# A change to a kernel

A Trainium2 kernel in Tile. Each change is traced through the code before it is run; then its result is given, and at the end why.

## The inputs

From the reference program:

~~~python
D_MODEL = 1024
BATCH = 1
SEQ = 512
DEPTH = 1
NSA_HEADS = 16
NSA_KV_GROUPS = 2
NSA_HEADS_PER_GROUP = NSA_HEADS // NSA_KV_GROUPS
NSA_HEAD_DIM = 64
CMP_BLOCK = 32
CMP_STRIDE = 16
CMP_HIDDEN = 256
SLC_BLOCK = 64
SLC_TOPN = 16
WINDOW = 512
Q_BLOCK = 128
ROPE_THETA = 500000.0
ROPE_DIM = NSA_HEAD_DIM // 4
FORCED_SCORE = 1.0e4
RET_HEADS = 8
RET_KEY_DIM = 64
RET_VAL_DIM = 128
RET_CHUNK = 128
RET_ROPE_THETA = 10000.0
D_FF = 2816
EPS = 1e-6
GN_EPS = 1e-5
NEG_INF = -1e30
NSA_Q_W = NSA_HEADS * NSA_HEAD_DIM
NSA_KV_W = NSA_KV_GROUPS * NSA_HEAD_DIM
NSA_GATE_W = 3 * NSA_HEADS
RET_QK_W = RET_HEADS * RET_KEY_DIM
RET_V_W = RET_HEADS * RET_VAL_DIM
IN_WIDTHS = (NSA_Q_W, NSA_KV_W, NSA_KV_W, NSA_KV_W, NSA_KV_W, NSA_KV_W, NSA_KV_W,
             NSA_GATE_W, RET_QK_W, RET_QK_W, RET_V_W, RET_V_W, 2 * D_MODEL)
D_IN = sum(IN_WIDTHS)
CHUNK = 64
SB_HEADS = 8
SB_HEAD_DIM = 64
SB_WIDTH = SB_HEADS * SB_HEAD_DIM
DA_HEADS = 4
DA_HEAD_DIM = 64
N_SUB = 3
NEG = -1e30
def setup_inputs(seed=0):
    out = dict(first_inputs(seed))
    for name, value in second_inputs(seed + 1).items():
        if name != "x":
            out[name + "_2"] = value
    return out
def setup_inputs(seed=0):
    import zlib
    import numpy as np
    out = dict(_drawn_inputs(seed))
    spreads = {}
    factors = {'ffn1_norm': 5.087,
     'mix_norm': 3.817,
     'cmp_pos_emb': 15.469,
     'ret_gn_gain': 22.806,
     'ffn2_norm': 19.424,
     'final_norm': 7.937,
     'b_ada_2': 3.785,
     'da_lambda_q1_2': 64.0,
     'da_lambda_k1_2': 64.0,
     'da_subln_2': 19.064,
     'norm_pre_2': 4.032,
     'norm_post_2': 4.082,
     'da_lambda_q2_2': 8.0,
     'da_lambda_k2_2': 7.623}
    for name, (base, spread) in spreads.items():
        noise = np.random.default_rng([zlib.crc32(name.encode()), seed]).standard_normal(out[name].shape)
        drawn = base * np.exp(spread * noise) if base else spread * noise
        out[name] = __import__('jax').numpy.asarray(drawn.astype(out[name].dtype))
    for name, factor in factors.items():
        out[name] = (out[name] * factor).astype(out[name].dtype)
    return out
~~~

## The kernel

This version passes the check below. Parts that the changes do not touch are left out, as marked.

~~~python
import math
from contextlib import ExitStack
from itertools import chain, islice
import numpy as np
import concourse.bass as bass
import concourse.tile as tile
from concourse import mybir
F32 = mybir.dt.float32
F32R = mybir.dt.float32r
AF = mybir.ActivationFunctionType
ALU = mybir.AluOpType
AX = mybir.AxisListType.X
P = 128
S = 512
D = 1024
KD = D // P
NT = S // P
FT = 22
CHUNKS = ((0, 8), (8, 8), (16, 6))
NEG = -1e30
# ... lines 21 to 26 stand in the diff
GATES = (0, 2, 1, 2, 1, 3, 1, 4)
BANKS = {"mm": 2, "S": 2, "T": 2, "o": 2}
LAMBDA_INIT = 0.8 - 0.6 * math.exp(0.0)
VC = {}
_n = 0
for _name, _w in (("ffn1_norm", 8), ("mix_norm", 8), ("gn", 8), ("ffn2_norm", 8), ("final_norm", 8),
                  ("c", 8), ("b_ada", 72), ("npre", 24), ("npost", 24), ("subln", 1),
                  ("lam", 4), ("pos", 16)):
    VC[_name] = _n
    _n += _w
NVEC = _n
SWAP8 = [i + 8 if i < 8 else i - 8 if i < 16 else i for i in range(32)]
SWAP16 = [(i + 16) % 32 for i in range(32)]
def drain(gen):
    for _ in gen:
        pass
def then(gen, f, *args):
    yield from gen
    f(*args)
    yield
class Emit:
    def __init__(self, ctx, tc, ins, out, dbg=None, stop=None):
        self.ctx, self.tc, self.nc, self.a, self.out = ctx, tc, tc.nc, ins, out
        self.dbg, self.stop = dbg or {}, stop
        e = ctx.enter_context
        self.const = e(tc.tile_pool(name="const", bufs=1))
        self.w = e(tc.tile_pool(name="w", bufs=1))
        self.hp = e(tc.tile_pool(name="hp", bufs=1))
        self.dram = e(tc.tile_pool(name="dram", bufs=1, space=bass.MemoryType.DRAM))
        self.psum = e(tc.tile_pool(name="psum", bufs=1, space=bass.MemoryType.PSUM))
    def sbuf(self, name):
        return self.tc.tile_pool(name=name, bufs=1)
    def bank(self, tag="mm", shape=(P, S), name="ps"):
        return self.psum.tile(list(shape), F32, tag=tag, name=name, bufs=BANKS[tag])
    def dump(self, name, t):
# ... lines 62 to 67 left out
    def constants(self):
# ... lines 69 to 74 left out
        self.eps, self.gneps, self.one = c[:, 0:1], c[:, 1:2], c[:, 2:3]
# ... lines 76 to 86 left out
        self.cols = self.const.tile([P, 7, KD], F32, tag="cols", name="cols")
    def v(self, name, i=0, n=1):
        return self.vec[:, VC[name] + i:VC[name] + i + n]
    def split(self, hi, lo, src):
        self.nc.scalar.copy(hi, src)
        self.nc.vector.tensor_sub(lo, src, hi.bitcast(F32))
    def slab(self, src, n=D, keep=None):
        raw = self.w.tile([P, D], F32, tag="wr", name="wr", bufs=4)
        self.nc.sync.dma_start(raw[:, :n], src.rearrange("p k c -> p (k c)") if len(src.shape) == 3 else src)
        if keep is None:
            hi = self.w.tile([P, D], F32R, tag="wh", name="wh", bufs=3)[:, :n]
            lo = self.w.tile([P, D], F32R, tag="wl", name="wl", bufs=3)[:, :n]
        else:
            hi, lo = keep
        self.split(hi, lo, raw[:, :n])
        return hi, lo
    def mm3(self, ps, wl, hs, cols=FULL, m=P, kmajor=False, out0=0):
        n, (c0, c1) = len(hs), cols
        passes = ((0, 0), (1, 0), (0, 1))
        seq = [(a, b, i) for i in range(n) for a, b in passes] if kmajor else \
            [(a, b, i) for a, b in passes for i in range(n)]
        for k, (a, b, i) in enumerate(seq):
            self.nc.tensor.matmul(ps[:m, c0 - out0:c1 - out0], wl[a][:, i * m:(i + 1) * m], hs[i][b][:, c0:c1],
                                  start=k == 0, stop=k == 3 * n - 1)
    def block_units(self, src, hs, box, n=D, m=P):
        ps, w = self.bank("mm"), self.slab(src, n)
        k = 0
        for a, b in ((0, 0), (1, 0), (0, 1)):
            for i in range(KD):
                self.nc.tensor.matmul(ps[:m], w[a][:, i * m:(i + 1) * m], hs[i][b], start=k == 0, stop=k == 23)
                k += 1
                if k % UNIT == 0 and k < 24:
                    yield
        box.append(ps)
    def block(self, src, hs, tag="mm"):
# ... lines 122 to 133 stand in the diff
        first = key not in accs
        if first:
            accs[key] = self.nrm.tile([P, 256], F32, tag="sqa", name="sqa", bufs=2)[:, :n]
        sq = accs[key] if first else self.nrm.tile([P, 256], F32, tag="sq", name="sq", bufs=2)[:, :n]
        self.nc.scalar.activation(sq, src, AF.Square, scale=scale)
        if not first:
            self.nc.vector.tensor_add(accs[key], accs[key], sq)
    def mean(self, accs, key):
        a = accs[key]
        ps = self.bank("o", name="ms")[:, :a.shape[-1]]
        self.nc.tensor.matmul(ps, self.ones_d, a, start=True, stop=True)
        return ps
# ... lines 146 to 153 stand in the diff
        r = pool.tile([P, S], F32, tag="gr", name="gr", bufs=1)
        nc.scalar.activation(r, src, AF.Square)
        yield
        ps = self.bank("o", name="ms")
        nc.tensor.matmul(ps, self.ones_p, r, start=True, stop=True)
        nc.scalar.activation(r, ps, AF.Ln, bias=eps)
        nc.scalar.activation(r, r, AF.Exp, scale=-0.5)
        return r
    def new_h(self):
        return [(self.hp.tile([P, S], F32R, tag="h", name="hh", bufs=16),
                 self.hp.tile([P, S], F32R, tag="h", name="hl", bufs=16)) for _ in range(KD)]
    def put_h(self, h, c, src, col, r, shift=None):
        nc = self.nc
        t = self.nrm.tile([P, 256], F32, tag="nt", name="nt", bufs=2)[:, :c[1] - c[0]]
        nc.vector.scalar_tensor_tensor(t, src, col, r, op0=ALU.mult, op1=ALU.mult)
        hi, lo = h[0][:, c[0]:c[1]], h[1][:, c[0]:c[1]]
        if shift is None:
            self.split(hi, lo, t)
# ... lines 172 to 178 stand in the diff
            s = pool.tile([P, S], F32, tag="silu", name="silu", bufs=2)
            nc.scalar.activation(s, pg, AF.Silu)
            nc.vector.tensor_mul(s, s, pu)
            hl = (pool.tile([P, S], F32R, tag="act", name="ah", bufs=18),
                  pool.tile([P, S], F32R, tag="act", name="al", bufs=18))
            self.split(*hl, s)
            acts[f] = hl
# ... lines 186 to 199 stand in the diff
            for f in range(max(f0, done), f0 + nf):
                act(f, self.block(a[wg][f], hs), self.block(a[wu][f], hs, "S"))
                if filler:
                    filler(pool, f)
            hl = [acts[f] for f in range(f0, f0 + nf)]
            n = nf * P
            if c < len(CHUNKS) - 1:
                for ob in range(KD):
                    ps = self.bank("mm" if ob % 2 else "S")
                    self.mm3(ps, self.slab(a[wd][ob][:, f0:f0 + nf, :], n), hl, kmajor=True)
                    down(ob, ps, FULL, c)
            else:
                ws = []
                for ob in range(KD):
# ... lines 214 to 222 stand in the diff
                take(ob, ps, cols)
            finish(cols)
    def tiles(self, pool, tag, n=KD):
        return [pool.tile([P, S], F32, tag=tag, name=tag, bufs=n) for _ in range(n)]
    def next_norm1(self, xs, gname, after=None):
        h, accs = self.new_h(), {}
        def take(ob, ps, cols):
            x = xs[ob][:, cols[0]:cols[1]]
            self.nc.vector.scalar_tensor_tensor(x, ps, 0.5, x, op0=ALU.mult, op1=ALU.add)
            self.acc(accs, cols, x)
        def finish(cols):
            r = self.root(self.mean(accs, cols))
            for d in range(KD):
                x = xs[d][:, cols[0]:cols[1]]
                self.put_h(h[d], cols, x, self.v(gname, d), r)
                if after:
                    after(d, cols)
        return h, take, finish
    def next_final(self, xs):
        nc = self.nc
        h, accs = self.new_h(), {}
        def take(ob, ps, cols):
            x = xs[ob][:, cols[0]:cols[1]]
            nc.vector.scalar_tensor_tensor(x, ps, 0.5, x, op0=ALU.mult, op1=ALU.add)
            self.acc(accs, (cols, 0), x)
            self.acc(accs, (cols, 1), x, self.v("final_norm", ob))
        def finish(cols):
            n = cols[1] - cols[0]
            r1 = self.root(self.mean(accs, (cols, 0)))
            m2 = self.mean(accs, (cols, 1))
            t = self.nrm.tile([P, 256], F32, tag="nt", name="nt", bufs=2)[:, :n]
            nc.vector.tensor_mul(t, m2, r1)
            nc.vector.tensor_mul(t, t, r1)
            r2 = self.root(t)
            nc.vector.tensor_mul(r2, r2, r1)
            for d in range(KD):
                self.put_h(h[d], cols, xs[d][:, cols[0]:cols[1]], self.cols[:, 6, d:d + 1], r2,
                           self.shift[:, 0, d:d + 1])
            for d in range(KD):
                x = xs[d][:, cols[0]:cols[1]]
                nc.vector.scalar_tensor_tensor(x, x, self.v("final_norm", d), r1, op0=ALU.mult, op1=ALU.mult)
        return h, take, finish
    def next_post(self, xs, ys, i, nxt, evac, out=None):
        nc = self.nc
        h, accs = (None if nxt is None else self.new_h()), {}
        def take(ob, ps, cols):
            y = ys[ob][:, cols[0]:cols[1]]
            evac(y, ps)
            self.acc(accs, (cols, 0), y)
        def finish(cols):
            r = self.root(self.mean(accs, (cols, 0)))
            for d in range(KD):
                x, y = xs[d][:, cols[0]:cols[1]], ys[d][:, cols[0]:cols[1]]
                nc.vector.scalar_tensor_tensor(y, y, self.post[:, i, d:d + 1], r, op0=ALU.mult, op1=ALU.mult)
                nc.vector.tensor_add(x, x, y)
                if nxt is None:
# ... lines 279 to 281 left out
            if nxt is None:
                return
            r = self.root(self.mean(accs, (cols, 1)))
            for d in range(KD):
                self.put_h(h[d], cols, xs[d][:, cols[0]:cols[1]], self.pre[:, nxt, d:d + 1], r,
                           self.shift[:, nxt, d:d + 1])
        return h, take, finish
    def vnat_units(self, src, hs, box):
        banks = [self.bank("mm", (P, 2, 256), "pv") for _ in range(2)]
        w = [self.slab(src[kh]) for kh in range(2)]
        for i in range(NT):
            n = 0
            for a, b in ((0, 0), (0, 1), (1, 0)):
                for k in range(KD):
                    self.nc.tensor.matmul(banks[i // 2][:, i % 2, :], hs[k][a][:, i * P:(i + 1) * P],
# ... lines 297 to 301 left out
        box.append(banks)
    def vsplit(self, pool, banks, tag, bufs):
        hi = pool.tile([P, NT, 256], F32R, tag=tag, name=tag + "h", bufs=bufs)
        lo = pool.tile([P, NT, 256], F32R, tag=tag, name=tag + "l", bufs=bufs)
        for b in range(2):
            self.split(hi[:, 2 * b:2 * b + 2, :], lo[:, 2 * b:2 * b + 2, :], banks[b])
        return hi, lo
    def vpairs(self, pool, banks, tag):
        t = pool.tile([P, NT, 4, 2, 64], F32R, tag=tag, name=tag, bufs=1)
        for b in range(2):
            v = t[:, 2 * b:2 * b + 2]
            self.split(v[:, :, :, 0], v[:, :, :, 1], banks[b].rearrange("p i (g c) -> p i g c", c=64))
# ... lines 314 to 323 left out
    def stack_k(self, pool, src, tag, bufs, heads=(0, 1)):
# ... lines 325 to 342 left out
    def evac(self, pool, ps, scale=1.0, tag="ev", bufs=2):
        t = pool.tile([P, S], F32, tag=tag, name=tag, bufs=bufs)
        self.nc.scalar.mul(t, ps, scale)
        return t
    def tri(self, pool, tag, bufs, dt=F32):
        a = pool.tile([P, 1280], dt, tag=tag, name=tag, bufs=bufs)
        return [a[:, OFFQ[i]:OFFQ[i] + P * (i + 1)] for i in range(NT)]
    def tri_t(self, pool, tag, bufs, dt=F32R):
        a = pool.tile([P, 1280], dt, tag=tag, name=tag, bufs=bufs)
        return [a[:, OFFK[j]:OFFK[j] + S - P * j] for j in range(NT)], a
    def transposes(self, pool, pv, js, tag):
# ... lines 354 to 357 left out
        for j in js:
            n = S - j * P
            ps = self.bank("T", name="pT")
# ... lines 361 to 370 left out
    def pv_block(self, o, vhl, col, m, pt, j, first=True, last=True):
        for k, (a, b) in enumerate(((0, 0), (0, 1), (1, 0))):
            self.nc.tensor.matmul(o[:m, j * P:S], vhl[a][:, j, col:col + m], pt[b],
                                  start=first and j + k == 0, stop=last and j + k == NT + 1)
    def pv_pairs(self, o, v, g, pt, j, first=True, last=True):
        for k in range(2):
            self.nc.tensor.matmul(o[:, j * P:S], v[:, j, g].rearrange("p a c -> p (a c)"), pt[k],
                                  start=first and j + k == 0, stop=last and j + k == NT)
# ... lines 379 to 382 left out
    def softmax_block(self, pool, i, q, kh, kl, mask, den, pv):
        nc = self.nc
        n = P * (i + 1)
        ps = self.bank("S", name="pS")
# ... lines 387 to 389 left out
        nc.vector.tensor_tensor_reduce(out=pv[i], in0=ps[:, :n], in1=mask[:, 384 - P * i:512],
                                       op0=ALU.add, op1=ALU.min, scale=-1.0, scalar=3e38, accum_out=mx)
        nc.scalar.activation(pv[i], pv[i], AF.Exp, bias=mx, scale=-1.0, accum_out=den[:, i:i + 1])
    def scores_t(self, j, k, q, bank="S"):
        n = S - j * P
        ps = self.bank(bank, name="pS")
# ... lines 396 to 399 left out
    def compress(self, pool, src, w1, box):
# ... lines 401 to 416 left out
        ps = self.bank("o", name="pc")
# ... lines 418 to 423 left out
                                     w[b][:, t * 256:(t + 1) * 256], start=k == 0, stop=k == 47)
                    k += 1
            yield
        hid = pool.tile([64, 256], F32, tag="hid", name="hid", bufs=1)
        th = pool.tile([64, 256], F32, tag="th", name="th", bufs=1)
        nc.scalar.copy(hid, ps[:64, :256])
        nc.vector.tensor_mul(th, hid, hid)
        nc.vector.tensor_scalar(th, th, 0.044715, 1.0, op0=ALU.mult, op1=ALU.add)
        nc.vector.tensor_mul(th, th, hid)
        nc.scalar.activation(th, th, AF.Tanh, scale=math.sqrt(2.0 / math.pi))
        nc.vector.scalar_tensor_tensor(hid, th, 1.0, hid, op0=ALU.add, op1=ALU.mult)
        yield
        yield
        pt = self.bank("T", name="pT")
        for i in range(2):
            nc.tensor.transpose(pt[:, i * 64:(i + 1) * 64], hid[:, i * P:(i + 1) * P], self.ident[:64, :64])
        box.append(pt)
    def nsa_consts(self, pool):
        nc, a = self.nc, self.a
        N = self.N = {}
        for nm, shape in (("rope_c", [S]), ("rope_s", [S]), ("mask", [S]), ("cmask", [2, NT, 32])):
            N[nm] = pool.tile([P] + shape, F32, tag=nm, name=nm)
            nc.sync.dma_start(N[nm], a[nm])
        for nm in ("kch", "kcl"):
            N[nm] = pool.tile([P, 2, 96], F32R, tag=nm, name=nm)
            nc.vector.memset(N[nm].bitcast(F32), 0.0)
        N["vc"] = pool.tile([P, 4, 2, 64], F32R, tag="vc", name="vc")
        N["gs"] = pool.tile([P, NT, 48], F32, tag="gs", name="gs")
    def nsa_kv(self, pool, ip, hs):
        nc, a, N = self.nc, self.a, self.N
        rcs = ip.tile([P, 2, 64], F32, tag="rcs", name="rcs")
        nc.sync.dma_start(rcs, a["rope_cmp"])
        self.pos2 = ip.tile([P, 2, 16], F32, tag="pos2", name="pos2")
        nc.sync.dma_start(self.pos2, a["pos2"])
        w2 = ip.tile([P, 2, P], F32, tag="w2", name="w2", bufs=1)
# ... lines 459 to 465 stand in the diff
        for nm, b in (("slc", 2), ("win", 3)):
            t = self.evac(ip, self.block(a["w_kv"][b], hs), bufs=3)
            N[nm] = pool.tile([P, S], F32, tag="kraw", name="kraw", bufs=2)
            self.rope(ip, t, N["rope_c"], N["rope_s"], SWAP8, N[nm])
        yield from ck
        pk = box.pop()
        cv = self.compress(ip, vc_t, "cmp_v_w1", box)
        next(cv)
        ht = ip.tile([P, 2, 64], F32, tag="ht", name="ht", bufs=1)
        nc.scalar.mul(ht, pk[:, :P].rearrange("p (k n) -> p k n", k=2), 0.5)
        yield
        ps = self.bank("o", name="pc")
        for i in range(2):
            nc.tensor.matmul(ps[:, :64], w2[:, i, :], ht[:, i, :], start=i == 0, stop=i == 1)
        kc0 = ip.tile([P, 64], F32, tag="kc0", name="kc0", bufs=1)
        nc.scalar.copy(kc0, ps[:, :64])
        self.rope(ip, kc0, rcs[:, 0, :], rcs[:, 1, :], SWAP8, kc0)
        self.split(N["kch"][:, :, 32:64], N["kcl"][:, :, 32:64], kc0.rearrange("p (g n) -> p g n", g=2))
        yield from cv
        pt = box.pop()
        hv = ip.tile([P, 2, 2, 2, 2, 2, 32], F32, tag="hv", name="hv", bufs=1)
        nc.gpsimd.memset(hv, 0.0)
        ptv = pt[:, :P].rearrange("p (k g n) -> p k g n", k=2, g=2)
        for e in range(2):
            for r in range(2):
                nc.scalar.mul(hv[:, :, :, e, r, e, :], ptv, 0.5)
        yield
        ps = self.bank("o", name="pc")
        for g in range(2):
            for e in range(2):
                o = ps[:, (2 * g + e) * 64:(2 * g + e + 1) * 64]
                for i in range(2):
                    nc.tensor.matmul(o, hv[:, i, g, e].rearrange("p r h n -> p (r h n)"), w2v[:, i, :],
                                     start=i == 0, stop=i == 1, skip_group_check=True)
        self.split(N["vc"][:, :, 0], N["vc"][:, :, 1], ps[:, :256].rearrange("p (g c) -> p g c", c=64))
    def nsa_gates(self, ip, hs):
# ... lines 502 to 504 left out
        gt = ip.tile([48, S], F32, tag="gat", name="gat", bufs=1)
        nc.scalar.activation(gt, box.pop()[:48], AF.Tanh, scale=0.5)
        yield
        pt = self.bank("T", name="pT")
# ... lines 509 to 517 left out
    def nsa_q(self, pool, hs, p):
        N, box = self.N, []
        yield from self.block_units(self.a["w_q"][p], hs, box)
        q0 = self.evac(pool, box.pop(), 0.125)
# ... lines 522 to 524 left out
    def nsa_cmp(self, pool, p):
# ... lines 526 to 528 left out
        ps = self.bank("S", name="pS")
# ... lines 530 to 538 left out
        pt = self.bank("T", name="pT")
# ... lines 540 to 548 left out
        nc.scalar.activation(pc, pc, AF.Exp)
# ... lines 550 to 553 left out
        nc.vector.reciprocal(st[:, 1], st[:, 1])
# ... lines 555 to 558 left out
        pt = self.bank("T", name="pT")
# ... lines 560 to 566 left out
    def nsa_scores(self, pool, h, box):
# ... lines 568 to 570 left out
        for br, nm in enumerate(("slc", "win")):
# ... lines 572 to 578 left out
            nc.vector.reciprocal(den, den)
# ... lines 580 to 584 left out
    def nsa_values(self, pool, h, pvs, ao):
        N = self.N
# ... lines 587 to 589 left out
        o = self.bank("o", name="po")
        self.nc.tensor.matmul(o, N["vc"][:, 2 * g + e].rearrange("p a c -> p (a c)"), N["pct"],
                              start=True, stop=False)
        for br, js in ((0, (2, 3)), (1, (0, 1)), (1, (2, 3)), (None, None)):
# ... lines 594 to 596 left out
            if br is not None:
# ... lines 598 to 600 left out
    def nsa_stream(self, pool, base, put):
        N = self.N
# ... lines 603 to 627 left out
    def ret_proj(self, pool, hs, t):
# ... lines 629 to 635 left out
        q0 = self.evac(pool, box.pop())
# ... lines 637 to 640 left out
        k0 = self.evac(pool, box.pop())
# ... lines 642 to 645 left out
        banks = box.pop()
        vf = pool.tile([P, NT, 2, P], F32, tag="vf", name="vf", bufs=1)
        st = pool.tile([P, NT, 2], F32, tag="rst", name="rst", bufs=2)
        for b in range(2):
            nc.scalar.copy(vf[:, 2 * b:2 * b + 2].rearrange("p i e c -> p i (e c)"), banks[b])
# ... lines 651 to 659 left out
    def ret_gate(self, pool, hs, h):
# ... lines 661 to 664 left out
        nc.scalar.activation(tg, pg, AF.Tanh, scale=0.5)
# ... lines 666 to 668 left out
    def ret_head(self, pool, h, put):
# ... lines 670 to 672 left out
        for j in range(NT):
            hl = self.pt_tile(pool, "rp", 2, S - j * P)
            self.split(*hl, self.scores_t(j, k, q))
            for part in hl:
                d = part[:, 0:P]
                nc.gpsimd.tensor_mul(d, d.bitcast(F32), self.causal)
            if j == 0:
                o = self.bank("o", name="po")
# ... lines 681 to 683 left out
            prev = hl
# ... lines 685 to 694 left out
    def gate(self, pool, dst, wg, ob, hs, bufs=2):
        box = []
        yield from self.block_units(self.a[wg][ob], hs, box)
        t = pool.tile([P, S], F32, tag="gt", name="gt", bufs=bufs)
        self.nc.scalar.activation(t, box.pop(), AF.Tanh, scale=0.5)
        self.nc.sync.dma_start(dst[ob], t)
        yield
    def merge(self, pool, name, na, nb, src_a, src_b, wa, wb, ga, gb, fused=False):
        nc, a = self.nc, self.a
        mids = []
        n_in = 2 * (na + nb)
        def sp(ip, n, src):
            out = []
            for i in range(n):
                t = src(ip, i)
                hl = (ip.tile([P, S], F32R, tag="in", name="inh", bufs=n_in),
                      ip.tile([P, S], F32R, tag="in", name="inl", bufs=n_in))
                self.split(*hl, t)
                out.append(hl)
            return out
        with self.sbuf(name + "i") as ip:
            def gated(w, hl, g, ob, bank):
                t = ip.tile([P, S], F32, tag="mt", name="mt", bufs=3)
                nc.sync.dma_start(t, g[ob])
                ps = self.bank(bank)
                self.mm3(ps, w, hl, kmajor=True)
                nc.vector.scalar_tensor_tensor(t, t, 1.0, ps, op0=ALU.add, op1=ALU.mult)
                return t
            ah, bh = sp(ip, na, src_a), sp(ip, nb, src_b)
            for ob in range(KD):
                w1 = self.slab(a[wa][ob])
                if fused:
                    n = na * P
                    w1, w2 = (w1[0][:, :n], w1[1][:, :n]), (w1[0][:, n:], w1[1][:, n:])
                ta = gated(w1, ah, ga, ob, "mm")
                if not fused:
                    w2 = self.slab(a[wb][ob])
                tb = gated(w2, bh, gb, ob, "S")
                nc.vector.tensor_add(ta, ta, tb)
                hl = (pool.tile([P, S], F32R, tag="mid", name="midh", bufs=2 * KD),
                      pool.tile([P, S], F32R, tag="mid", name="midl", bufs=2 * KD))
# ... lines 736 to 742 stand in the diff
                keep = None
# ... lines 744 to 750 stand in the diff
        def put_a(p, t):
            nc.sync.dma_start(da[p], t)
        def put_r(h, t):
            nc.sync.dma_start(dr[h], t)
        with self.sbuf("mx1") as pool:
            gates = chain.from_iterable(self.gate(pool, d, w, ob, hs) for ob in range(KD)
                                        for d, w in ((ga, "w_gma"), (gr, "w_gmr")))
            self.causal = pool.tile([P, P], F32, tag="causal", name="causal")
            nc.sync.dma_start(self.causal, a["causal"])
            self.nsa_consts(pool)
            with self.sbuf("mx1i") as ip:
                fill = chain(self.nsa_v(pool, hs), self.nsa_gates(ip, hs), self.nsa_q(pool, hs, 0))
                for _ in self.nsa_kv(pool, ip, hs):
                    next(fill, None)
                drain(fill)
            with self.sbuf("mx1w") as wp:
                att = self.nsa_stream(wp, pool, put_a)
                for p in range(8):
                    q = self.nsa_q(pool, hs, p + 1) if p < 7 else ()
                    own = islice(gates, 4 * GATES[p])
                    if p % 2 == 0:
                        fill, ret = chain(q, self.ret_proj(pool, hs, p // 2), own), iter(())
                    else:
                        fill = chain(self.ret_gate(pool, hs, p - 1), q, self.ret_gate(pool, hs, p), own)
                        ret = chain(self.ret_head(pool, p - 1, put_r), self.ret_head(pool, p, put_r))
                    for s in range(24):
                        next(att)
                        next(fill, None)
                        if s % 3:
                            next(ret, None)
                    drain(fill)
                    drain(ret)
                for _ in att:
                    next(gates, None)
                drain(gates)
        return da, dr, ga, gr
    def ada(self, pool, n):
# ... lines 788 to 796 left out
        for b in range(2):
            ps = self.bank("S", (P, NT, P), "pa")
# ... lines 799 to 803 left out
    def ada_cols(self):
        nc = self.nc
        m = self.mod.rearrange("p (i k d) -> p i k d", i=3, k=3)
        self.pre, self.post = self.cols[:, 0:3], self.cols[:, 3:6]
        nc.vector.scalar_tensor_tensor(self.pre, m[:, :, 1], 1.0,
# ... lines 809 to 813 left out
        nc.vector.tensor_mul(self.cols[:, 6], self.pre[:, 0], self.v("final_norm", 0, 8))
        self.shift = m[:, :, 0]
    def stick_consts(self, pool):
        nc = self.nc
        N = self.N = {}
# ... lines 819 to 826 left out
    def sb_qk(self, pool, hs, t, pre=None):
        a, N, box = self.a, self.N, []
        if pre:
            box.append(pre[0])
        else:
            yield from self.block_units(a["w_qa_2"][t], hs, box)
        qq = self.stack_q(pool, self.evac(pool, box.pop(), 0.125), "sq", 4)
        yield
        if pre:
            box.append(pre[1])
        else:
            yield from self.block_units(a["w_ka_2"][t], hs, box)
        kk = self.stack_k(pool, self.evac(pool, box.pop()), "sk", 4)
# ... lines 840 to 850 left out
    def sb_scores(self, pool, h):
# ... lines 852 to 860 left out
        nc.scalar.activation(sp, sp, AF.Exp)
        nc.scalar.activation(sp, sp, AF.Ln, bias=self.one)
# ... lines 863 to 870 left out
    def sb_sums(self, pool, h):
        nc, N = self.nc, self.N
        zt, z, sph, spl = N["z", h]
        for b in range(NT):
            n = S - b * P
            ps = self.bank("T", name="pS")
            k, last = 0, 2 * (NT - b) - 1
            for j in range(b, NT):
                for part in (sph, spl):
                    nc.tensor.matmul(ps[:, (j - b) * P:n], N["tri"] if j == b else N["one"], part[j],
                                     start=k == 0, stop=k == last)
# ... lines 882 to 886 left out
        nc.scalar.activation(z, z, AF.Exp)
        (wh, h1), (wl, l1) = self.tri_t(pool, "swh", 1), self.tri_t(pool, "swl", 1)
        self.split(h1, l1, z)
        N["w", h] = wh, wl
        yield
    def sb_values(self, h, ya):
        wh, wl = self.N["w", h]
        o = self.bank("o", name="po")
        for j in range(NT):
            self.pv_pairs(o, self.N["sv", h // 4], h % 4, (wh[j], wl[j]), j)
# ... lines 897 to 916 left out
    def diff_consts(self, pool):
# ... lines 918 to 921 left out
        ps = self.bank("o", name="pl")
        nc.tensor.matmul(ps[:, :2], self.ones, lm[:, 0:2], start=True, stop=True)
        nc.scalar.activation(lm[:, 0:2], ps[:, :2], AF.Exp)
# ... lines 925 to 927 left out
    def da_qk(self, pool, hs, t):
        a, N, box = self.a, self.N, []
        yield from self.block_units(a["w_qd_2"][t], hs, box)
        qq = self.stack_q(pool, self.evac(pool, box.pop(), 0.125), "dq", 2)
        yield
        yield from self.block_units(a["w_kd_2"][t], hs, box)
        kk = self.stack_k(pool, self.evac(pool, box.pop()), "dk", 4)
        N["da", t] = qq, kk
        yield
    def da_head(self, pool, t, put):
        nc, lm, N = self.nc, self.lm, self.N
        bias = pool.tile([P, S], F32, tag="bias", name="bias", bufs=1)
        nc.sync.dma_start(bias, self.a["da_bias"][t])
# ... lines 941 to 943 left out
        for c in range(2):
            pvs.append(self.tri(pool, "p", 2))
            for i in range(NT):
                self.softmax_block(pool, i, qq[c], *kk[c], bias, den[:, c], pvs[c])
                if i % 2:
                    yield
        nc.vector.reciprocal(den, den)
        nc.vector.tensor_scalar(den[:, 1], den[:, 1], lm[:, 2:3], None, op0=ALU.mult)
        for i in range(NT):
            nc.vector.tensor_scalar(pvs[0][i], pvs[0][i], den[:, 0, i:i + 1], None, op0=ALU.mult)
            nc.vector.scalar_tensor_tensor(pvs[0][i], pvs[1][i], den[:, 1, i:i + 1], pvs[0][i],
                                           op0=ALU.mult, op1=ALU.add)
        yield
        pt = self.transposes(pool, pvs[0], (0, 1), "pt")
        yield
        o = self.bank("o", name="po")
        v, m = N["dv", t // 2], (t % 2) * P
        for j in pt:
            self.pv_block(o, v, m, P, pt[j], j)
        pt = self.transposes(pool, pvs[0], (2, 3), "pt")
        yield
        for j in pt:
            self.pv_block(o, v, m, P, pt[j], j)
        of = pool.tile([P, S], F32, tag="of", name="of", bufs=1)
        nc.scalar.copy(of, o)
        yield
        r = yield from self.root_of(pool, of, self.eps)
        nc.vector.scalar_tensor_tensor(of, of, lm[:, 3:4], r, op0=ALU.mult, op1=ALU.mult)
        put(t, of)
        yield
    def mixer2(self, hs):
        nc, a = self.nc, self.a
        da, dr = (self.dram.tile([4, P, S], F32, tag="y" + n, name="y" + n) for n in "ad")
        ga, gd = (self.dram.tile([KD, P, S], F32, tag="e" + n, name="e" + n) for n in "ad")
        with self.sbuf("mx2") as pool:
            self.stick_consts(pool)
# ... lines 980 to 986 stand in the diff
            def dv(t):
                return self.v_group(pool, hs, a["w_vd_2"][t], ("dv", t))
            def sq(t):
                return self.sb_qk(pool, hs, t)
            def dq(t):
                return self.da_qk(pool, hs, t)
            def g(n):
                return islice(gates, 4 * n)
            plan = [(dq(0), sv(0)), (sq(1), dv(0)), (dq(1), g(2)), (sq(2), g(2)), (dq(2), g(1)),
                    (sq(3), sv(1), dv(1)), (dq(3), g(1)), (g(4),), (g(4),), (g(2),)]
            sb = self.sb_stream(pool, lambda t, y: nc.sync.dma_start(da[t], y))
            dd = iter(())
            for r in range(10):
                units = [8, 8, 8, 8, 8, 8, 8, 8, 8, 8][r]
                fill = chain(*plan[r])
                if r % 2 == 1 and r < 9:
                    drain(dd)
                    dd = self.da_head(pool, r // 2, lambda t, y: nc.sync.dma_start(dr[t], y))
                for s in range(7):
                    next(sb)
                    next(fill, None)
                    if s in (1, 2, 4, 6, 5):
                        next(dd, None)
                    next(fill, None)
                    if s < 2 or r == 5:
                        next(fill, None)
                drain(fill)
            drain(sb)
            drain(dd)
            drain(gates)
        return da, dr, ga, gd
    def reload(self, d):
        def src(ip, i):
            t = ip.tile([P, S], F32, tag="back", name="back", bufs=2)
            self.nc.sync.dma_start(t, d[i])
            return t
        return src
    def emit_out(self, ts):
        for i in range(KD):
            self.nc.sync.dma_start(self.out[i], ts[i])
    def run(self):
        nc, a = self.nc, self.a
        with self.sbuf("x1") as xp:
            self.nrm = xp
            xs = self.tiles(xp, "x")
            for c in HALVES:
                for i in range(KD):
                    nc.sync.dma_start(xs[i][:, c[0]:c[1]], a["x"][i][:, c[0]:c[1]])
            self.constants()
            h0, accs = self.new_h(), {}
            for c in HALVES:
                for d in range(KD):
                    self.acc(accs, c, xs[d][:, c[0]:c[1]])
                r = self.root(self.mean(accs, c))
                for d in range(KD):
                    self.put_h(h0[d], c, xs[d][:, c[0]:c[1]], self.v("ffn1_norm", d), r)
            dx = self.dram.tile([KD, P, S], F32, tag="dx", name="dx")
            def spill(d, c):
                nc.sync.dma_start(dx[d][:, c[0]:c[1]], xs[d][:, c[0]:c[1]])
# ... lines 1046 to 1052 stand in the diff
            for i in range(KD):
                nc.sync.dma_start(xs[i], dx[i])
            with self.sbuf("n1") as self.nrm:
                with self.sbuf("m1") as pool:
# ... lines 1057 to 1063 stand in the diff
                            self.ada(pool, f // 2)
                        if f == 18:
                            self.ada_cols()
# ... lines 1067 to 1075 stand in the diff
                    mids = self.merge(pool, "m2", 4, 4, self.reload(da), self.reload(dr),
# ... lines 1077 to 1091 stand in the diff
        def down(ob, ps, cols, c):
            if c == 0:
                nc.scalar.copy(ys[ob], ps)
            elif cols == FULL:
                nc.vector.tensor_add(ys[ob], ys[ob], ps)
            else:
# ... lines 1098 to 1104 stand in the diff
    if cols is not None:
        w = w[:, cols]
    k, n = w.shape
    return np.ascontiguousarray(w.reshape(k // P, P, n // P, P).transpose(2, 1, 0, 3))
def pack_nat(w):
    w = np.asarray(w)
    n = w.shape[1] // 256
    return np.ascontiguousarray(
        w.reshape(2, 4, P, n, 256).transpose(3, 0, 2, 1, 4).reshape(n, 2, P, 1024))
def cols(v):
    return np.asarray(v).reshape(-1, P).T
def pad_col(v):
    v = np.asarray(v).reshape(-1)
    out = np.zeros((P, 1), v.dtype)
    out[:v.size, 0] = v
    return out
def rope_tables(pos, rot, theta):
    half = rot // 2
    fr = np.float32(theta) ** (-(np.arange(half, dtype=np.float32) * np.float32(2.0) / np.float32(rot)))
    ang = (np.asarray(pos, np.float32)[:, None] * fr[None, :].astype(np.float32)).astype(np.float32)
    return np.cos(ang.astype(np.float64)), np.sin(ang.astype(np.float64))
def shape_constants():
    out = {}
    out["ident"] = np.eye(P, dtype=np.float32)
    def nsa(pos):
        c, s = rope_tables(pos, 16, 500000.0)
        ct = np.ones((64, len(pos)))
        st = np.zeros((64, len(pos)))
        ct[0:8], ct[8:16] = c.T, c.T
        st[0:8], st[8:16] = -s.T, s.T
        return np.tile(ct, (2, 1)).astype(np.float32), np.tile(st, (2, 1)).astype(np.float32)
    out["rope_c"], out["rope_s"] = nsa(np.arange(S))
    c, s = nsa(np.tile(np.arange(32) * 16 + 31, 2))
    out["rope_cmp"] = np.stack([c, s], 1)
    kk = np.arange(S) - 384
# ... lines 1140 to 1154 left out
    ct, st = c[:, f].T, np.where(d < 32, -1.0, 1.0)[:, None] * s[:, f].T
# ... lines 1156 to 1166 left out
def layout(i):
    g = {k: np.asarray(v) for k, v in i.items()}
    out = shape_constants()
    out["x"] = np.ascontiguousarray(g["x"][0].T.reshape(KD, P, S))
# ... lines 1171 to 1177 left out
    for k in (1, 2):
        for n in ("gate", "up", "down"):
            out[f"ffn{k}_w_{n}"] = pack(g[f"ffn{k}_w_{n}"][0])
# ... lines 1181 to 1184 left out
    out["w_kv"] = pack(np.concatenate([kc, vc, ks, kw], 1))
# ... lines 1186 to 1201 left out
    out["w_out"] = pack(g["w_out"][0])
    out["w_ada"] = np.ascontiguousarray(g["w_ada_2"][0].reshape(KD, P, 9, D).transpose(2, 0, 1, 3))
    for k in (1, 2):
        for n in ("gate", "up", "down"):
            out[f"ffn{k}_w_{n}_2"] = pack(g[f"ffn{k}_w_{n}_2"][0])
# ... lines 1207 to 1209 left out
    out["w_qa_2"], out["w_ka_2"], out["w_va_2"] = pack(qa), pack(ka), pack_nat(va)
# ... lines 1211 to 1213 left out
    out["w_out_2"] = pack(g["w_out_2"][0])
    return out
def kernel(**inputs):
# ... lines 1217 to 1227 left out
    return np.ascontiguousarray(got.reshape(D, S).T)[None]
~~~

## The check

Each version is built for the chip and then run in the instruction-level simulator with its race detector on. The run must end, and the outputs must be finite and agree with the reference within bounds. A version can fail by a data race, a semaphore race, a deadlock, NaN or inf, wrong values, a read of memory that it has not written, or a refusal by the build. The simulator fills memory that was never written with NaN and refuses most reads of bytes that still belong to an earlier tile. Tile gives a tile its slot at its first write; tiles of one tag take their slots in the order in which the code first writes them, while other ready work may be reordered; a deadlock over slots is found when the kernel is built.

## Change 1, to the kernel above

~~~diff
--- before.py
+++ after.py
@@ -21,6 +21,9 @@
 BIG = 1e30
 FULL = (0, S)
 HALVES = ((0, 256), (256, 512))
+THIRDS = ((0, 256), (256, 384), (384, 512))
+CUTS = {"x": HALVES, "mx1": HALVES, "f2": HALVES, "fb1": HALVES, "mx2": THIRDS, "fb2": THIRDS, "end": THIRDS}
+SPLIT = {"x": 1, "f2": 3, "fb1": 3, "fb2": 3}
 OFFQ = (0, 128, 384, 768)
 OFFK = (0, 512, 896, 1152)
 UNIT = 6
@@ -122,12 +125,12 @@
         ps = self.bank(tag)
         self.mm3(ps, self.slab(src), hs)
         return ps
-    def blocks_by_halves(self, srcs, hs, keep=None):
+    def blocks_by_pieces(self, srcs, hs, cuts, keep=None):
         w = [self.slab(s, keep=keep[i] if keep and i < len(keep) else None) for i, s in enumerate(srcs)]
-        banks = [self.bank("mm" if i < 2 else "S") for i in range(len(srcs))]
-        for c in HALVES:
+        banks = [self.bank(("mm", "S", "T")[i // 2]) for i in range(len(srcs))]
+        for c in cuts:
             for ps, wl in zip(banks, w):
-                self.mm3(ps, wl, hs, cols=c)
+                self.mm3(ps, wl, hs, cols=c, kmajor=True)
         return banks
     def acc(self, accs, key, src, scale=1.0):
         n = src.shape[-1]
@@ -146,8 +149,8 @@
     def root(self, ps, eps=None):
         n = ps.shape[-1]
         r = self.nrm.tile([P, 256], F32, tag="rstd", name="rstd", bufs=3)[:, :n]
-        self.nc.scalar.activation(r, ps, AF.Ln, bias=self.eps if eps is None else eps)
-        self.nc.scalar.activation(r, r, AF.Exp, scale=-0.5)
+        self.nc.scalar.activation(r, ps, AF.Sqrt, bias=self.eps if eps is None else eps)
+        self.nc.vector.reciprocal(r, r)
         return r
     def root_of(self, pool, src, eps):
         nc = self.nc
@@ -172,7 +175,7 @@
         else:
             nc.scalar.activation(hi, t, AF.Identity, bias=shift)
             nc.vector.scalar_tensor_tensor(lo, t, shift, hi.bitcast(F32), op0=ALU.add, op1=ALU.subtract)
-    def ffn(self, pool, hs, wg, wu, wd, down, finish, filler=None, nsplit=1):
+    def ffn(self, pool, hs, wg, wu, wd, down, finish, first, last, filler=None):
         nc, a = self.nc, self.a
         acts = {}
         def act(f, pg, pu):
@@ -186,14 +189,15 @@
         def kept(n):
             t = pool.tile([P, 3072], F32R, tag="wk", name="wk", bufs=4)
             return [t[:, i * n:(i + 1) * n] for i in range(3072 // n)]
-        done = 0
+        nsplit, done = SPLIT[first], 0
         for c, (f0, nf) in enumerate(CHUNKS):
             if c == 0:
                 keep = None
                 if nsplit > 1:
                     parts = kept(D) + kept(D)
                     keep = [(parts[2 * i], parts[2 * i + 1]) for i in range(3)]
-                banks = self.blocks_by_halves([a[w][f] for f in range(nsplit) for w in (wg, wu)], hs, keep)
+                banks = self.blocks_by_pieces([a[w][f] for f in range(nsplit) for w in (wg, wu)], hs,
+                                              CUTS[first], keep)
                 for f in range(nsplit):
                     act(f, banks[2 * f], banks[2 * f + 1])
                 done = nsplit
@@ -214,9 +218,9 @@
                     if ob % 2 == 0:
                         parts = kept(n)
                     ws.append(self.slab(a[wd][ob][:, f0:f0 + nf, :], n, parts[2 * (ob % 2):2 * (ob % 2) + 2]))
-                self.last_products(ws, hl, lambda ob, ps, cols: down(ob, ps, cols, c), finish)
-    def last_products(self, ws, hl, take, finish):
-        for cols in HALVES:
+                self.last_products(ws, hl, lambda ob, ps, cols: down(ob, ps, cols, c), finish, CUTS[last])
+    def last_products(self, ws, hl, take, finish, cuts):
+        for cols in cuts:
             for ob in range(KD):
                 ps = self.bank("mm" if ob % 2 else "S")[:, :cols[1] - cols[0]]
                 self.mm3(ps, ws[ob], hl, cols=cols, kmajor=True, out0=cols[0])
@@ -459,7 +463,8 @@
         nc.sync.dma_start(w2, a["cmp_k_w2"])
         w2v = ip.tile([P, 2, 64], F32, tag="w2v", name="w2v", bufs=1)
         nc.sync.dma_start(w2v, a["cmp_v_w2"])
-        kc_t, vc_t = (self.evac(ip, b, bufs=3) for b in self.blocks_by_halves([a["w_kv"][0], a["w_kv"][1]], hs))
+        kc_t, vc_t = (self.evac(ip, b, bufs=3) for b in self.blocks_by_pieces([a["w_kv"][0], a["w_kv"][1]], hs,
+                                                                            CUTS["mx1"]))
         box = []
         ck = self.compress(ip, kc_t, "cmp_k_w1", box)
         next(ck)
@@ -736,7 +741,7 @@
                 self.split(*hl, ta)
                 mids.append(hl)
         return mids
-    def out_products(self, name, wout, mids, take, finish):
+    def out_products(self, name, wout, mids, take, finish, last):
         with self.sbuf(name) as pool:
             ws = []
             for ob in range(KD):
@@ -744,7 +749,7 @@
                 if ob < KD - 1:
                     keep = [pool.tile([P, D], F32R, tag="wo", name="wo", bufs=2 * KD - 2) for _ in range(2)]
                 ws.append(self.slab(self.a[wout][ob], keep=keep))
-            self.last_products(ws, mids, take, finish)
+            self.last_products(ws, mids, take, finish, CUTS[last])
     def mixer1(self, hs):
         nc, a = self.nc, self.a
         da, dr, ga, gr = (self.dram.tile([KD, P, S], F32, tag="d" + n, name="d" + n) for n in ("a", "r", "ga", "gr"))
@@ -980,7 +985,7 @@
             self.diff_consts(pool)
             gates = chain.from_iterable(self.gate(pool, d, w, ob, hs, 1) for ob in range(KD)
                                         for d, w in ((ga, "w_ga_2"), (gd, "w_gd_2")))
-            pre = self.blocks_by_halves([a["w_qa_2"][0], a["w_ka_2"][0]], hs)
+            pre = self.blocks_by_pieces([a["w_qa_2"][0], a["w_ka_2"][0]], hs, CUTS["mx2"])
             drain(self.sb_qk(pool, hs, 0, pre))
             def sv(t):
                 return self.v_group(pool, hs, a["w_va_2"][t], ("sv", t))
@@ -1046,7 +1051,7 @@
             h1, take, finish = self.next_norm1(xs, "mix_norm", spill)
             with self.sbuf("f1") as pool:
                 self.ffn(pool, h0, "ffn1_w_gate", "ffn1_w_up", "ffn1_w_down",
-                         lambda ob, ps, cols, c: self.down1(xs, take, ob, ps, cols, c), finish)
+                         lambda ob, ps, cols, c: self.down1(xs, take, ob, ps, cols, c), finish, "x", "mx1")
         da, dr, ga, gr = self.mixer1(h1)
         with self.sbuf("x2") as xp:
             xs = self.tiles(xp, "x")
@@ -1057,7 +1062,7 @@
                     mids = self.merge(pool, "m1", 8, 8, self.reload(da), self.reload(dr),
                                       "w_branch_nsa", "w_branch_ret", ga, gr)
                     h2, take, finish = self.next_norm1(xs, "ffn2_norm")
-                    self.out_products("m1o", "w_out", mids, take, finish)
+                    self.out_products("m1o", "w_out", mids, take, finish, "f2")
                 with self.sbuf("f2") as pool:
                     def filler(pool, f):
                         if f % 2 == 1 and f < 18:
@@ -1067,9 +1072,10 @@
                     self.shift = self.mod.rearrange("p (i k d) -> p i k d", i=3, k=3)[:, :, 0]
                     h3, take3, finish3 = self.next_final(xs)
                     self.ffn(pool, h2, "ffn2_w_gate", "ffn2_w_up", "ffn2_w_down",
-                             lambda ob, ps, cols, c: self.down1(xs, take3, ob, ps, cols, c), finish3, filler)
+                             lambda ob, ps, cols, c: self.down1(xs, take3, ob, ps, cols, c), finish3,
+                             "f2", "fb1", filler)
                 with self.sbuf("y1") as yp:
-                    h4 = self.ffn_ada(yp, xs, h3, 0, 1, 1)
+                    h4 = self.ffn_ada(yp, xs, h3, 0, 1, 1, "fb1", "mx2")
             da, dr, ga, gr = self.mixer2(h4)
             with self.sbuf("n2") as self.nrm:
                 with self.sbuf("m2") as pool:
@@ -1077,15 +1083,15 @@
                                       "w_br_2", None, ga, gr, fused=True)
                     ys = self.tiles(pool, "y")
                     h5, take, finish = self.next_post(xs, ys, 1, 2, lambda y, ps: nc.scalar.mul(y, ps, 0.5))
-                    self.out_products("m2o", "w_out_2", mids, take, finish)
+                    self.out_products("m2o", "w_out_2", mids, take, finish, "fb2")
                 with self.sbuf("y2") as yp:
-                    self.ffn_ada(yp, xs, h5, 2, 2, None)
+                    self.ffn_ada(yp, xs, h5, 2, 2, None, "fb2", "end")
     def down1(self, xs, take, ob, ps, cols, c):
         if cols == FULL:
             self.nc.vector.scalar_tensor_tensor(xs[ob], ps, 0.5, xs[ob], op0=ALU.mult, op1=ALU.add)
         else:
             take(ob, ps, cols)
-    def ffn_ada(self, yp, xs, hs, i, k, nxt):
+    def ffn_ada(self, yp, xs, hs, i, k, nxt, first, last):
         nc = self.nc
         ys = self.tiles(yp, "y")
         h, take, finish = self.next_post(xs, ys, i, nxt, lambda y, ps: nc.vector.tensor_add(y, y, ps), self.out)
@@ -1098,7 +1104,7 @@
                 take(ob, ps, cols)
         with self.sbuf(f"fb{k}") as pool:
             self.ffn(pool, hs, f"ffn{k}_w_gate_2", f"ffn{k}_w_up_2", f"ffn{k}_w_down_2", down, finish,
-                     nsplit=2 if i else 1)
+                     first, last)
         return h
 def pack(w, cols=None):
     w = np.asarray(w)
~~~

### Trace

1. The hunks, in order.
- Constants: adds `THIRDS`, `CUTS` and `SPLIT`.
- `blocks_by_pieces`: banks take tags mm, S, T two by two; cuts come from an argument; `kmajor=True`.
- `root`: Ln/Exp becomes `AF.Sqrt` on Scalar plus a Vector reciprocal, on tag rstd.
- `ffn`: takes `first` and `last`; `nsplit` comes from `SPLIT[first]`; tags wk, wh, wl and act.
- `last_products`: loops over `cuts`.
- `nsa_kv`, `out_products`, `mixer2`: pass cuts.
- `run` and `ffn_ada`: pass names. The f2 call moves from the default of 1 to `SPLIT["f2"]`.

2. Do all names resolve? The `first` values are "x", "f2", "fb1" and "fb2", and all four are keys of `SPLIT`. The `last` values are "mx1", "f2", "fb1", "mx2", "fb2" and "end", and all are in `CUTS`. In the f2 call `"f2", "fb1", filler` fill first, last and filler in signature order. `first` and `last` sit after `finish` in `ffn_ada` as well. These close.

3. Slots in `blocks_by_pieces` at nsplit 3. There are six slabs. `kept(D)` gives 3072//1024 = 3 parts, so two calls give 6 parts and 3 (hi, lo) pairs. Slabs 0, 1 and 2 are kept. Slabs 3, 4 and 5 take wh and wl, which have `bufs=3`. All six can live together with none left over. wr has 4 slots and each is free after its split. wk has 4 slots, of which 2 are used here. The last chunk has n = 6*128 = 768, giving 4 parts per tile and 4 tiles. Two of those take free slots and two take the slots of the kept gate/up weights, whose readers were traced long before. No wait cycle arises.

4. PSUM banks. Indices i = 0..5 give mm, mm, S, S, T, T. `BANKS` holds 2 for each of these, 8 banks in all. With nsplit 1 both banks are mm. Each `act` reads its two banks and frees them. The next users, `self.block(...)` on mm and S, wait for `act(0, ...)` and `act(1, ...)`, which depend on nothing later. This closes.

5. Accumulation in pieces. For cuts (0,256), (256,384), (384,512) in one bank, `start=k == 0` of piece 2 clears the bits of the whole bank but not its data, as the Trainium skill's PSUM page states. Would piece 1 lose its sum? Its 24 matmuls are all issued before piece 2 starts, since `self.mm3(ps, wl, hs, cols=c, kmajor=True)` finishes a whole group per bank. Matmuls start and complete in program order. `kmajor` only permutes the 24 terms: start falls on k = 0 and stop on k = 23. Piece 1 stands.

6. `last_products` with THIRDS. The bank slice is `[:, :cols[1] - cols[0]]`, 256, 128 and 128 wide. mm3 writes `c0 - out0 : c1 - out0`, which for (384,512) is 0:128. `acc` slices sqa and sq to n = 128. `mean` takes width 128 from the accumulator. `put_h` slices nt to 128. The keys are distinct tuples. In `next_post` a piece holds one sqa for `(cols, 0)`, and its `finish` reads a second key `(cols, 1)`, whose writing lines are left out. At most two per piece fit sqa `bufs=2`. The pieces cover 0..512 without a gap.

7. `root`. `Sqrt` reads PSUM or SBUF on Scalar with the `[P,1]` bias `self.eps`, which is legal. The reciprocal runs in place in SBUF on Vector. 1/sqrt(v+eps) equals exp(-0.5 ln(v+eps)). The Trainium skill's ScalarE page recommends reciprocal and Sqrt in place of Rsqrt, and warns that sqrt's ULP budget is loose at 65536, with 58 ULP measured on [1,2). Relative to fp32 that measured figure is small. In `next_final`, `self.root(t)` reads a written t. This closes.

8. `ffn` and the filler. Question: does the larger `nsplit` skip anything besides products? The early branch runs `for f in range(nsplit):` / `act(f, banks[2 * f], banks[2 * f + 1])`, then `done = nsplit`. It never calls `filler`. The only calls are in `for f in range(max(f0, done), f0 + nf):`.
- Before: the f2 call used `nsplit=1`, so filler saw f = 1..21.
- After: `SPLIT["f2"]` is 3. Chunk 0 gives range(3, 8), chunk 1 gives 8..15, chunk 2 gives 16..21.

9. What does the filler do? `if f % 2 == 1 and f < 18:` / `self.ada(pool, f // 2)`. Before, f = 1, 3, 5, ..., 17 gave n = 0..8, which are nine calls. That matches `w_ada` laid out with leading dimension 9 and `b_ada` of 72 = 9*8 columns. After, f = 3, 5, ..., 17 give n = 1..8, which are eight calls. `ada(pool, 0)` is never called. f = 18 is still visited, so `ada_cols()` runs.

10. Who reads group 0? `m = self.mod.rearrange("p (i k d) -> p i k d", i=3, k=3)` places group n = 3i + k. So n = 0 is i = 0, k = 0, and `self.shift = m[:, :, 0]` takes k = 0. Then `self.shift[:, 0, d:d + 1]` for d = 0..7 is exactly columns 0..7 of `mod`, the eight columns of n = 0. `next_final.finish` passes it to `put_h`, where `nc.scalar.activation(hi, t, AF.Identity, bias=shift)` reads it for the first piece (0, 256) and again for the second.

11. Could another line write those columns? `ada`'s body and part of `constants` are left out. The printed calls of `ada` are only those of the filler. `ada_cols` builds pre, post and cols from `mod`, and its printed lines write nothing into `mod`. A hidden prefill of `mod` would turn this into a wrong shift and wrong values. No printed line shows one.

12. Would the tile have a slot? The n = 1 call is traced before the read, so if `ada` writes its group into `mod`, the tile is placed while columns 0..7 stay unwritten. Those bytes hold the simulator's NaN fill. The read as bias would carry NaN into hi, lo, h3 and every later product. Neither engine order nor reordering changes this.

13. Remaining places. The other three `ffn` calls pass no filler, so nsplit 1 or 3 skips nothing there. `act` has 18 slots, and chunk 0 needs 16. `nsa_kv` and `mixer2` pass two sources, so both banks are mm as before. These close.

14. Weighing. The bank, slot, cut and Sqrt changes hold. The skipped filler at f = 1 is certain on every schedule and is met at the end of the second FFN. The shift of the first adaptive block is read without ever being computed. The first event is a read of never-written memory, with NaN as its consequence. Wrong values remain possible only if hidden lines prefill `mod`.

Verdict before the run: it reads memory that it has not written, or goes out of bounds (chance of passing: 4 in 100).

### Result

The version read memory that it had not written, or went out of bounds.

~~~text
RuntimeError: Attempt to read data for sbuf tensor mod_112 (id: 20) accessed memory that's uninitialized
~~~

## Trying a fix

Step 8 found this fault, and steps 9 and 10 carry it to the read. The sbuf tensor `mod_112` (id 20) is the `mod` tile, whose eight columns of group 0 `ada(pool, 0)` never computed. The split branch has to visit `filler` for its own f.

~~~diff
--- before.py
+++ after.py
@@ -201,4 +201,7 @@
                 for f in range(nsplit):
                     act(f, banks[2 * f], banks[2 * f + 1])
+                if filler:
+                    for f in range(nsplit):
+                        filler(pool, f)
                 done = nsplit
             for f in range(max(f0, done), f0 + nf):
~~~

The new loop visits f = 0, 1, 2, so f = 1 restores `ada(pool, 0)` and all nine groups are computed before `ada_cols()` at f = 18. It stands after every `act`, so the six banks have their readers traced before `ada` asks for its S banks. The total of `ada` calls is the earlier nine. What remains is a slot or numeric fault in left-out lines that the missing write hid, which looks unlikely. Chance of passing: 91 in 100.

The patched version passed the check.

The run confirms that visiting `filler` for f = 0, 1, 2 supplies the missing group, and it showed no further fault; the patched version was not run on a chip. The patch cures the fault and takes no line of the change back. `ada(pool, 0)` is now traced after `act(2, ...)`. The other three `ffn` calls pass no filler, so no printed place needs the same repair. The change's other hunks were not tested one by one.

## Why change 1 failed

The rule that decides the case is the code's own: each group of `mod` that is read needs its call of `ada`, and those calls hang on the trips of the ordinary loop. The kernel before the change was protected by the default `nsplit=1`, which began the filler at f = 1. On a chip the shift would be whatever SBUF held there, so the result would be wrong (not run).

The trace in hindsight. The forecast before the run was right, and steps 8 to 10 decided it and hold. Step 11 rested on left-out lines, namely the body of `ada` and part of `constants`; the message settles that nothing had filled the columns read. Step 12 depended on the same left-out body and said so with its "if"; its NaN would have been a consequence, and the checker stopped at the read. The trace named no second fault, and the run of the patched version showed none.

To carry over. When a change raises the count of loop trips handled by a special early branch, list every side job the ordinary loop does per trip, such as a filler callback, and check that each index it must cover is still visited.
